# A change to a kernel

A Trainium2 kernel in Tile. Each change is traced through the code before it is run; then its result is given, and at the end why.

## The inputs

From the reference program:

~~~python
D_MODEL = 1024
BATCH = 1
SEQ = 512
DEPTH = 2
GRID_W = 64
CTX_LEN = 256
ROPE_BASE = 10000.0
LN_EPS = 1e-6
RMS_EPS = 1e-6
RET_HEADS = 4
RET_HEAD_DIM = 128
RET_WIDTH = RET_HEADS * RET_HEAD_DIM
RET_CHUNK = 128
MLA_HEADS = 4
MLA_Q_RANK = 384
MLA_KV_RANK = 256
MLA_NOPE = 128
MLA_ROPE = 64
MLA_V = 128
MLA_WIDTH = MLA_HEADS * MLA_V
ATTN_BLOCK = 128
LRU_WIDTH = 512
LRU_BLOCKS = 8
LRU_BLOCK = LRU_WIDTH // LRU_BLOCKS
LRU_C = 8.0
LRU_CONV = 4
SSD_HEADS = 8
SSD_HEAD_DIM = 64
SSD_WIDTH = SSD_HEADS * SSD_HEAD_DIM
SSD_GROUPS = 2
SSD_STATE = 128
SSD_CONV = 4
SSD_CHUNK = 128
SSD_XBC = SSD_WIDTH + 2 * SSD_GROUPS * SSD_STATE
N_BRANCH = 4
BRANCH_WIDTH = 512
D_FF = 2816
FFN_CONV = 3
DEEPNORM_ALPHA = (2 * DEPTH) ** 0.25
DEEPNORM_BETA = (8 * DEPTH) ** -0.25
IN_SPLITS = (N_BRANCH * D_MODEL, RET_WIDTH, RET_WIDTH, RET_WIDTH, RET_WIDTH, MLA_Q_RANK, MLA_KV_RANK, MLA_ROPE, LRU_WIDTH, LRU_WIDTH, SSD_WIDTH, SSD_XBC, 2 * SSD_HEADS)
IN_WIDTH = sum(IN_SPLITS)
~~~

The reference program's inputs, by name, type and shape:

~~~text
x: float32 [1, 512, 1024]
c: float32 [1, 1024]
ctx: float32 [1, 256, 1024]
c_ctx: float32 [1024]
ada_w: float32 [2, 1024, 6144]
ada_b: float32 [2, 6144]
w_in: float32 [2, 1024, 9424]
ret_decay: float32 [2, 2, 4]
ret_gn_w: float32 [2, 512]
ret_gn_b: float32 [2, 512]
mla_q_norm: float32 [2, 384]
mla_w_uq: float32 [2, 384, 768]
mla_kv_norm: float32 [2, 256]
mla_w_ukv: float32 [2, 256, 1024]
lru_conv_w: float32 [2, 4, 512]
lru_conv_b: float32 [2, 512]
lru_gate_w: float32 [2, 2, 2, 8, 64, 64]
lru_gate_b: float32 [2, 2, 2, 512]
lru_lambda: float32 [2, 2, 512]
ssd_conv_w: float32 [2, 4, 1024]
ssd_conv_b: float32 [2, 1024]
ssd_dt_bias: float32 [2, 2, 8]
ssd_a_log: float32 [2, 2, 8]
ssd_d: float32 [2, 8]
ssd_norm_w: float32 [2, 512]
w_branch: float32 [2, 4, 512, 1024]
w_out: float32 [2, 1024, 1024]
ln1_w: float32 [2, 1024]
ln1_b: float32 [2, 1024]
ffn_w_up: float32 [2, 1024, 5632]
ffn_conv_w: float32 [2, 3, 5632]
ffn_conv_b: float32 [2, 5632]
ffn_w_down: float32 [2, 2816, 1024]
ln2_w: float32 [2, 1024]
ln2_b: float32 [2, 1024]
~~~

## The kernel

This version passes the check below. Parts that the changes do not touch are left out, as marked.

~~~python
import numpy as np
import concourse.bass as bass
import concourse.tile as tile
from concourse import mybir
F32 = mybir.dt.float32
F32R = mybir.dt.float32r
AF = mybir.ActivationFunctionType
ALU = mybir.AluOpType
AX = mybir.AxisListType
PSUM = bass.MemoryType.PSUM
DRAM = bass.MemoryType.DRAM
P = 128
D = 1024
DEPTH = 2
SEQ = 512
CTX = 256
T = CTX + SEQ
NT = T // P
D_FF = 2816
NF = D_FF // P
LN_EPS = 1e-6
RMS_EPS = 1e-6
ALPHA = (2 * DEPTH) ** 0.25
RET_SCALE = 128 ** -0.5
MLA_SCALE = 192 ** -0.5
GELU_C = (2.0 / np.pi) ** 0.5
SEG_C = (0, CTX)
SEG_L = (CTX, SEQ)
N_SLOT = 32
N_SLOT_FF = 22
N_HALF = 14
_CO = {}
_n = 0
for _name, _w in (("ident", 128), ("cosr", 256), ("sinr", 256), ("cosm", 128), ("sinm", 128), ("posf", 128), ("posb", 128), ("mu", 128), ("ml", 128), ("rowf", 128), ("rowb", 128), ("col", 2), ("sel", 2)):
    _CO[_name] = (_n, _w)
    _n += _w
NCONST = _n
_PO = {}
_n = 0
for _name, _w in (("gn_w", 4), ("gn_b", 4), ("qn", 3), ("kvn", 2), ("lcw", 16), ("lcb", 4), ("lgb", 16), ("lam", 8), ("scw", 32), ("scb", 8), ("snw", 4), ("fcw", 132), ("fcb", 44)):
    _PO[_name] = (_n, _w)
    _n += _w
NPV = _n
NPR = 48
TCOPT = dict(schedule_with_timeline_sim=True)
def MARK(nc, name):
    pass
def trunk(tc, xin, cc, const, pv, pr, rows, ada_b, ada_w, w_in, w_uq, w_ukv, w_lg, w_br, w_out, w_up, w_dn, out):
    nc = tc.nc
    uid = [0]
    def nm(p):
        uid[0] += 1
        return f"{p}{uid[0]}"
    from contextlib import ExitStack
    with ExitStack() as ctx:
        E = ctx.enter_context
        cp = E(tc.tile_pool(name="cp", bufs=1))
        lp = E(tc.tile_pool(name="lp", bufs=1))
        sm = E(tc.tile_pool(name="sm", bufs=4))
        tp = E(tc.tile_pool(name="tp", bufs=4))
        wp = E(tc.tile_pool(name="wp", bufs=3))
        hp = E(tc.tile_pool(name="hp", bufs=16))
        cur = []
        dp = E(tc.tile_pool(name="dp", bufs=1, space=DRAM))
        pg = E(tc.tile_pool(name="pg", bufs=4, space=PSUM))
        pc = E(tc.tile_pool(name="pc", bufs=4, space=PSUM))
        act, dve, pool, pe, sy = nc.scalar, nc.vector, nc.gpsimd, nc.tensor, nc.sync
        def S(dt=F32, w=T):
            return cur[-1].tile([P, w], dt, tag="q" if w == 512 and len(cur) == 2 else "s", name=nm("s"), **({"bufs": N_HALF} if w == 512 and len(cur) == 2 else {}))
        def G():
            return pg.tile([P, 512], F32, tag="g", name=nm("g"))
        def C():
            return pc.tile([P, 512], F32, tag="c", name=nm("c"))
        def small(n, tag="sm", dt=F32):
            return sm.tile([P, n], dt, tag=tag, name=nm(tag))
        def T256(dt=F32, tag="t"):
            return tp.tile([P, 256], dt, tag=tag, name=nm("t"), bufs=3 if tag == "t" else 4)
        def tt(o, a, b, op):
            dve.tensor_tensor(out=o, in0=a, in1=b, op=op)
        def ts(o, a, s1, op0, s2=None, op1=None):
            if s2 is None:
                dve.tensor_scalar(out=o, in0=a, scalar1=s1, scalar2=None, op0=op0)
            else:
                dve.tensor_scalar(out=o, in0=a, scalar1=s1, scalar2=s2, op0=op0, op1=op1)
        def stt(o, a, s, b, op0, op1):
            dve.scalar_tensor_tensor(out=o, in0=a, scalar=s, in1=b, op0=op0, op1=op1)
        MUL, ADD, SUB, MAX, MIN = ALU.mult, ALU.add, ALU.subtract, ALU.max, ALU.min
        cst = cp.tile([P, NCONST], F32, name="cst")
        sy.dma_start(out=cst, in_=const)
        def K(name):
            o, w = _CO[name]
            return cst[:, o:o + w]
        ident = K("ident")
        cosr = K("cosr").rearrange("p (a o b) -> p a o b", a=4, o=1)
        sinr = K("sinr").rearrange("p (a o b) -> p a o b", a=4, o=1)
        cosm = K("cosm").rearrange("p (a o b) -> p a o b", a=4, o=1)
        sinm = K("sinm").rearrange("p (a o b) -> p a o b", a=4, o=1)
        identr = cp.tile([16, 16], F32R, name="identr")
        act.copy(identr, ident[0:16, 0:16])
        nhalf = cp.tile([P, 16], F32, name="nhalf")
        dve.memset(nhalf, -0.5)
        def rpow(o, a):
            pool.tensor_tensor(out=o, in0=a, in1=nhalf[:, 0:a.shape[-1]], op=ALU.pow)
        def unit(ap, f=1024, shape=None):
            with tc.high_priority():
                raw = wp.tile([P, 1024], F32, tag="wr", name=nm("wr"))
                sy.dma_start(out=raw[:, 0:f], in_=ap[:, 0:f])
                hi = wp.tile([P, 1024], F32R, tag="wh", name=nm("wh"))
                act.copy(hi[:, 0:f], raw[:, 0:f])
                lo = wp.tile([P, 1024], F32R, tag="wl", name=nm("wl"))
                tt(lo[:, 0:f], raw[:, 0:f], hi[:, 0:f].bitcast(F32), SUB)
            if shape is None:
                return hi, lo
            a, b = shape
            return (hi[:, 0:f].rearrange("p (a b) -> p a b", a=a), lo[:, 0:f].rearrange("p (a b) -> p a b", a=a))
        def split(src, hi, lo):
            act.copy(hi, src)
            tt(lo, src, hi.bitcast(F32), SUB)
        def mm3(o, sh, sl, mh, ml, start, stop):
            pe.matmul(o, lhsT=sh, rhs=mh, start=start, stop=False)
            pe.matmul(o, lhsT=sh, rhs=ml, start=False, stop=False)
            pe.matmul(o, lhsT=sl, rhs=mh, start=False, stop=stop)
        def fm(wh, wl, nk, x, segs):
            res = []
            for off, n in segs:
                ps = G()
                for k in range(nk):
                    xh, xl = x[k]
                    mm3(ps[:, 0:n], wh[:, k, :], wl[:, k, :], xh[:, off:off + n], xl[:, off:off + n], k == 0, k == nk - 1)
                res.append((ps, off, n))
            return res
        def tm(units, cols, x, pairs):
            ps = {p: G().rearrange("p (a b) -> p a b", a=2) for p in pairs}
            nk_all = sum(n for _, n in units)
            k = 0
            for (wh, wl), n in units:
                for kk in range(n):
                    xh, xl = x[k]
                    for p in pairs:
                        for a in range(2):
                            t0 = (2 * p + a) * P
                            o = ps[p][:, a, 0:cols]
                            sh, sl = xh[:, t0:t0 + P], xl[:, t0:t0 + P]
                            wkh, wkl = wh[:, kk, :], wl[:, kk, :]
                            first = k == 0 and a == 0
                            last = k == nk_all - 1 and a == 1
                            pe.matmul(o, lhsT=sh, rhs=wkh, start=first, stop=False, skip_group_check=True)
                            pe.matmul(o, lhsT=sl, rhs=wkh, start=False, stop=False, skip_group_check=True)
                            pe.matmul(o, lhsT=sh, rhs=wkl, start=False, stop=last, skip_group_check=True)
                    k += 1
            return ps
        def log1p_of(o, u, n):
            w = S()
            d, r, s, s2, h = (w[:, i * n:(i + 1) * n] for i in range(5))
            ts(d, u, 2.0, ADD)
            dve.reciprocal(r, d)
            tt(s, u, r, MUL)
            tt(s2, s, s, MUL)
            ts(h, s2, 2.0 / 17.0, MUL, 2.0 / 15.0, ADD)
            for k in (13, 11, 9, 7, 5, 3, 1):
                tt(h, h, s2, MUL)
                ts(h, h, 2.0 / k, ADD)
            tt(o, h, s, MUL)
        def exp_negabs(o, x, n):
            stt(o, x, -1.0, x, MUL, MIN)
            act.activation(out=o, in_=o, func=AF.Exp)
        cct = cp.tile([P, 16], F32, name="cct")
        sy.dma_start(out=cct, in_=cc)
        cth = small(16, "cth")
        act.activation(out=cth, in_=cct, func=AF.Tanh, scale=0.5)
        stt(cth, cth, 1.0, cct, ADD, MUL)
        sc = cp.tile([P, 8, 4], F32R, name="sc")
        c3 = cth.rearrange("p (a b) -> p a b", a=8)
        act.activation(out=sc[:, :, 0:2], in_=c3, func=AF.Copy, scale=0.5)
        stt(sc[:, :, 2:4], c3, 0.5, sc[:, :, 0:2].bitcast(F32), MUL, SUB)
        modc = [cp.tile([P, 4, 2, 8], F32, name=f"modc{l}") for l in range(DEPTH)]
        modr = [dp.tile([2, 2, 2, 512], F32, name=f"modr{l}") for l in range(DEPTH)]
        sel = K("sel")
        MODV = {0: 0, 1: 1, 3: 2, 4: 3}
        def ada_block(l, b):
            r5 = sm.tile([5, 512], F32, tag="row", name=nm("r5"), bufs=2)
            sy.dma_start(out=r5[4:5, :], in_=ada_b[l:l + 1, b * 512:(b + 1) * 512])
            ps = G()
            for u in range(4):
                wh, wl = unit(ada_w[l, b, u], shape=(2, 512))
                for kk in range(2):
                    k = 2 * u + kk
                    pe.matmul(ps[0:4, :], lhsT=sc[:, k, :], rhs=wh[:, kk, :], start=k == 0, stop=False)
                    pe.matmul(ps[0:4, :], lhsT=sc[:, k, :], rhs=wl[:, kk, :], start=False, stop=k == 7)
                yield
            act.copy(r5[0:4, :], ps[0:4, :])
            vec, half = b // 2, b % 2
            p2 = C()
            if vec in MODV:
                for j in range(4):
                    pe.matmul(p2[:, 2 * j:2 * j + 2], lhsT=r5[:, j * P:(j + 1) * P], rhs=sel[0:5, :], start=j == 0, stop=j == 3, skip_group_check=True)
                o = modc[l][:, MODV[vec], :, 4 * half:4 * half + 4]
                i = p2[:, 0:8].rearrange("p (j s) -> p s j", s=2)
                if vec in (1, 4):
                    ts(o, i, 1.0, ADD)
                else:
                    dve.tensor_copy(o, i)
            else:
                pe.matmul(p2[0:2, :], lhsT=sel[0:5, :], rhs=r5, start=True, stop=True)
                g2 = sm.tile([2, 512], F32, tag="row", name=nm("g2"), bufs=2)
                act.copy(g2, p2[0:2, :])
                sy.dma_start(out=modr[l][0 if vec == 2 else 1, :, half, :], in_=g2)
            yield
        def ada_all(l, blocks):
            for b in blocks:
                yield from ada_block(l, b)
        def drain(g, n=10 ** 9):
            for _ in range(n):
                if next(g, "end") == "end":
                    return
        def ln_stats(halves, eps=LN_EPS):
            st = sm.tile([P, 2, 6], F32, tag="st", name=nm("st"))
            for i, h in enumerate(halves):
                dve.bn_stats(st[:, i, :], h)
            mv = small(2, "mv")
            dve.bn_aggr(mv, st)
            rs = small(2, "rs")
            ts(rs[:, 0:1], mv[:, 1:2], eps, ADD)
            rpow(rs[:, 1:2], rs[:, 0:1])
            return mv[:, 0:1], rs[:, 1:2]
        def to_hT(l, which, pair, xh, hT):
            strm = 1 if pair == 0 else 0
            t0 = 2 * pair * P
            mc = modc[l]
            for kp in range(4):
                ps = C().rearrange("p (k a b) -> p k a b", k=2, a=2)
                for k2 in range(2):
                    k = 2 * kp + k2
                    for a in range(2):
                        pe.transpose(ps[:, k2, a, :], xh[a][k // 4][:, (k % 4) * P:(k % 4 + 1) * P], ident)
                for k2 in range(2):
                    k = 2 * kp + k2
                    tmp = T256()
                    ts(tmp, ps[:, k2, :, :].rearrange("p a b -> p (a b)"), mc[:, 2 * which + 1, strm, k:k + 1], MUL, mc[:, 2 * which, strm, k:k + 1], ADD)
                    split(tmp, hT[k][0][:, t0:t0 + 256], hT[k][1][:, t0:t0 + 256])
        def new_hT():
            return [(hp.tile([P, T], F32R, tag="h", name=nm("hh")), hp.tile([P, T], F32R, tag="h", name=nm("hl"))) for _ in range(8)]
        def normalise(halves, dst):
            mu, rs = ln_stats(halves)
            for h, d in zip(halves, dst):
                ts(d, h, mu, SUB, rs, MUL)
        def load_gate(l, which, s):
            bc = {}
            for h in range(2):
                bc["g", s, h] = S(w=512)
                sy.dma_start(out=bc["g", s, h], in_=modr[l][which, s, h:h + 1, :].to_broadcast([P, 512]))
            return bc
        def load_bc(l, which):
            bc = load_gate(l, which, 0)
            for i, n in enumerate("wb"):
                for h in range(2):
                    t = S(w=512)
                    sy.dma_start(out=t, in_=rows[l, 2 * which + i:2 * which + i + 1, 512 * h:512 * (h + 1)].to_broadcast([P, 512]))
                    bc[n, h] = t
            return bc
# ... lines 261 to 285 left out
        def tm_wide(units, nk, xsl):
            ps = [[G(), G()] for _ in range(2)]
            for k in range(nk):
                wh, wl = units(k)
                x = xsl(k)
                for a in range(2):
                    xh, xl = x[a]
                    for h in range(2):
                        cs = slice(512 * h, 512 * (h + 1))
                        pe.matmul(ps[a][h], lhsT=xh, rhs=wh[:, cs], start=k == 0, stop=False)
                        pe.matmul(ps[a][h], lhsT=xl, rhs=wh[:, cs], start=False, stop=False)
                        pe.matmul(ps[a][h], lhsT=xh, rhs=wl[:, cs], start=False, stop=k == nk - 1)
            return ps
        def conv(ps, dst, wcol, bcol, taps):
            left = (taps - 1) // 2
            for p, off, n in ps:
                act.activation(out=dst[:, off:off + n], in_=p[:, 0:n], func=AF.Identity, bias=bcol, scale=wcol(left))
                for k in range(taps):
                    s = k - left
                    if s == 0:
                        continue
                    a, b = max(0, -s), n - max(0, s)
                    stt(dst[:, off + a:off + b], p[:, a + s:b + s], wcol(k), dst[:, off + a:off + b], MUL, ADD)
        def layer_prep(l):
            q = {}
            v = lp.tile([P, NPV], F32, tag="pv", name=nm("pv"))
            sy.dma_start(out=v, in_=pv[l])
            r = lp.tile([P, NPR], F32, tag="pr", name=nm("pr"))
            sy.dma_start(out=r, in_=pr[l:l + 1, :].to_broadcast([P, NPR]))
            def V(name, a=0, b=None):
                o, w = _PO[name]
                return v[:, o + a:o + (w if b is None else b)]
# ... lines 318 to 325 left out
            lg = lp.tile([P, 8], F32, tag="lgr", name=nm("lgr"))
# ... lines 327 to 330 left out
            l4 = lp.tile([P, 16], F32, tag="l4", name=nm("l4"))
# ... lines 332 to 334 left out
            gb = lp.tile([P, 16], F32, tag="gb", name=nm("gb"))
# ... lines 336 to 338 left out
            gn = lp.tile([P, 8], F32, tag="gn", name=nm("gn"))
# ... lines 340 to 342 left out
            scw = lp.tile([P, 40], F32, tag="scw", name=nm("scw"))
# ... lines 344 to 346 left out
            fcg = lp.tile([P, 88], F32, tag="fcg", name=nm("fcg"))
# ... lines 348 to 351 left out
            a = lp.tile([P, 1, 16], F32, tag="sa", name=nm("sa"))
# ... lines 353 to 357 left out
        def retention(q, W, hT, full):
# ... lines 359 to 361 left out
            kd = lp.tile([P, 8], F32, tag="kd", name=nm("kd"))
            cd = lp.tile([P, 8], F32, tag="cd", name=nm("cd"))
# ... lines 364 to 378 left out
            V = q["V"]
            vv = {}
            for h in range(4):
                us = [(unit(W(), shape=(4, 256)), 4) for _ in range(2)]
                ps = tm(us, 256, hT, (1, 2, 0))
                qs, ks = S(), S()
                q3 = qs.rearrange("p (a b) -> p a b", a=6)
# ... lines 386 to 390 left out
                if h % 2 == 0:
                    us = [(unit(W(), shape=(4, 256)), 4) for _ in range(2)]
                    ps = tm(us, 256, hT, (1, 2, 0))
                    for j in range(2):
                        t = S()
# ... lines 396 to 399 left out
                wh, wl = unit(W(), shape=(8, 128))
                gps = fm(wh, wl, 8, hT, [SEG_L] + ([SEG_C] if full else []))
                gs = S()
                for p, off, n in gps:
# ... lines 404 to 433 left out
                for d, order, vs in ((0, (0, 1, 2, 3, 4, 5), vf), (1, (1, 0, 5, 4, 3, 2), vb)):
# ... lines 435 to 437 left out
                    for i, c in enumerate(order[:-1]):
                        if i % 4 == 0:
                            kv = C()
                        o = kv[:, (i % 4) * P:(i % 4 + 1) * P]
                        pe.matmul(o, lhsT=k3[:, c, :], rhs=vs[:, c * P:(c + 1) * P], start=True, stop=True)
                        nxt = order[i + 1]
                        if i == 0:
# ... lines 445 to 449 left out
                mv = sm.tile([P, 6, 2], F32, tag="mvr", name=nm("mvr"))
                rs = sm.tile([P, 2, 6], F32, tag="rsr", name=nm("rsr"))
                for c0, cn in ((2, 4),) + (((0, 2),) if full else ()):
                    ps = C()
                    for c in range(cn):
                        cs = slice((c0 + c) * P, (c0 + c + 1) * P)
                        pe.matmul(ps[:, c * P:(c + 1) * P], lhsT=kT[:, cs], rhs=qT[:, cs], start=True, stop=True)
                    g = S(w=512).rearrange("p (a b) -> p a b", a=4)
                    tt(g[:, 0:cn, :], ps[:, 0:cn * P].rearrange("p (a b) -> p a b", a=cn), dm[:, h:h + 1, :].to_broadcast([P, cn, P]), MUL)
# ... lines 459 to 488 left out
        def mla_proj(q, W, hT, full):
            V = q["V"]
            dt = lp.tile([P, 6, 16], F32, tag="dt", name=nm("dt"))
# ... lines 492 to 497 left out
            us = [(unit(W(), shape=(4, 256)), 4) for _ in range(2)]
            ps = tm(us, 256, hT, qp)
            for p in qp:
                act.copy(a[p][:, :, 0:256], ps[p])
            us = [(unit(W(), 832, shape=(4, 208)), 4) for _ in range(2)]
            ps = tm(us, 208, hT, (1, 2, 0))
            for p in (1, 2, 0):
                if p in qp:
                    act.copy(a[p][:, :, 256:384], ps[p][:, :, 0:P])
                act.copy(b[p][:, :, 256:320], ps[p][:, :, P:192])
                dve.tensor_copy(dt[:, 2 * p:2 * p + 2, :], ps[p][:, :, 192:208])
            us = [(unit(W(), shape=(4, 256)), 4) for _ in range(2)]
            ps = tm(us, 256, hT, (1, 2, 0))
            for p in (1, 2, 0):
                act.copy(b[p][:, :, 0:256], ps[p])
            ss = sm.tile([P, 3, 12], F32, tag="ss", name=nm("ss"))
# ... lines 514 to 547 left out
            for p in (1, 2, 0):
# ... lines 549 to 568 left out
                act.copy(kB[:, 2 * p * P:(2 * p + 2) * P], ps[:, 256:512])
            return lat, (kA, kB), dt
        def mla_core(q, WQ, WK, lat, kr, full):
            outs = []
# ... lines 573 to 629 left out
            for h in range(4):
# ... lines 631 to 633 left out
                for grp in ((2, 3, 4, 5),) + (((0, 1),) if full else ()):
                    ops = C()
                    for gi, t in enumerate(grp):
# ... lines 637 to 640 left out
                        for i, (off, n) in enumerate(ksegs):
                            ps = G()
                            pe.matmul(ps[:, 0:n], lhsT=qn[h][:, qs], rhs=kn[h][:, off:off + n], start=True, stop=False)
                            pe.matmul(ps[:, 0:n], lhsT=q_r[:, qs], rhs=k_r[:, off:off + n], start=False, stop=True)
                            dve.tensor_reduce(out=mx[:, i:i + 1], in_=ps[:, 0:n], axis=AX.X, op=MAX)
                            sps.append((ps, off, n))
# ... lines 647 to 677 left out
        def lru(q, W, WG, hT, full):
            V = q["V"]
            outs = []
            lo_ = 0 if full else CTX
            osl = slice(lo_, T)
            gm = None
            for f in range(4):
                wh, wl = unit(W(), shape=(8, 128))
                ps = fm(wh, wl, 8, hT, [SEG_C, SEG_L])
                u = S()
                conv(ps, u, lambda k: V("lcw", 4 * k + f, 4 * k + f + 1), V("lcb", f, f + 1), 4)
                wh, wl = unit(W(), shape=(8, 128))
                gps = fm(wh, wl, 8, hT, ([SEG_C] if full else []) + [SEG_L])
                gg, t = S(), S()
                for p, off, n in gps:
                    act.copy(gg[:, off:off + n], p[:, 0:n])
                act.activation(out=t[:, osl], in_=gg[:, osl], func=AF.Square)
                ts(t[:, osl], t[:, osl], 0.044715, MUL, 1.0, ADD)
                tt(t[:, osl], t[:, osl], gg[:, osl], MUL)
                act.activation(out=t[:, osl], in_=t[:, osl], func=AF.Tanh, scale=GELU_C)
                stt(gg[:, osl], t[:, osl], 1.0, gg[:, osl], ADD, MUL)
                if f % 2 == 0:
                    gm = wp.tile([P, 1024], F32, tag="wr", name=nm("wg"))
                    sy.dma_start(out=gm, in_=WG(f // 2))
                g4 = gm.rearrange("p (a b) -> p a b", a=8)
                hh = []
                for d in range(2):
                    t0, t1, a_, = S(), S(), S()
                    for g, dst in ((0, t0), (1, t1)):
                        i = 4 * (f % 2) + 2 * d + g
                        j = 8 * d + 4 * g + f
                        for off, n in (SEG_C, SEG_L):
                            z = C()
                            pe.matmul(z[:, 0:n], lhsT=g4[:, i, :], rhs=u[:, off:off + n], start=True, stop=True)
                            act.activation(out=dst[:, off:off + n], in_=z[:, 0:n], func=AF.Tanh, scale=0.5, bias=q["gb"][:, j:j + 1])
                    c = 4 * d + f
                    nsp, psp = q["l4"][:, c:c + 1], q["l4"][:, 8 + c:9 + c]
                    act.activation(out=a_, in_=t0, func=AF.Exp, scale=nsp, bias=nsp)
                    act.activation(out=t0, in_=t0, func=AF.Tanh, scale=psp, bias=psp)
                    s = S()
                    tt(s, a_, a_, MUL)
                    stt(s, s, 1.0, t0, ADD, MUL)
                    act.activation(out=s, in_=s, func=AF.Sqrt, scale=0.25)
                    stt(t1, t1, 1.0, u, ADD, MUL)
                    tt(s, s, t1, MUL)
                    h_ = S()
                    if d == 0:
                        dve.tensor_tensor_scan(out=h_, data0=a_, data1=s, initial=0.0, op0=MUL, op1=ADD)
                    else:
                        dve.tensor_tensor_scan(out=h_[:, 0:CTX][:, ::-1], data0=a_[:, 0:CTX][:, ::-1], data1=s[:, 0:CTX][:, ::-1], initial=0.0, op0=MUL, op1=ADD)
                        dve.tensor_tensor_scan(out=h_[:, CTX:T][:, ::-1], data0=a_[:, CTX:T][:, ::-1], data1=s[:, CTX:T][:, ::-1], initial=h_[:, 0:1], op0=MUL, op1=ADD)
                    hh.append(h_)
                tt(hh[0][:, osl], hh[0][:, osl], hh[1][:, osl], ADD)
                stt(gg[:, osl], hh[0][:, osl], 0.5, gg[:, osl], MUL, MUL)
                oT = (S(F32R), S(F32R))
                split(gg[:, osl], oT[0][:, osl], oT[1][:, osl])
                outs.append(oT)
            return outs
        def ssd(q, W, hT, dt, full):
            V = q["V"]
            qch = list(range(6)) if full else [2, 3, 4, 5]
            dtt = lp.tile([P, 6, 16, 1], F32, tag="dtt", name=nm("dtt"))
# ... lines 740 to 742 left out
            x3 = x.rearrange("p (c x) -> p c x", c=6)
            tt(x3, dt, q["dtb"].rearrange("p (o x) -> p o x", o=1).to_broadcast([P, 6, 16]), ADD)
            exp_negabs(e, x, 96)
            log1p_of(lgp, e, 96)
# ... lines 747 to 749 left out
            ps = C()[:, 0:96].rearrange("p (c x) -> p c x", c=6)
            pe.matmul(ps[:, :, 0:8], lhsT=K("mu"), rhs=dA3[:, :, 0:8], start=True, stop=True)
            pe.matmul(ps[:, :, 8:16], lhsT=K("ml"), rhs=dA3[:, :, 8:16], start=True, stop=True)
            ac = lp.tile([P, 6, 16], F32, tag="ac", name=nm("ac"))
            dve.tensor_copy(ac, ps)
            ps = C()[:, 0:96].rearrange("p (c x) -> p c x", c=6)
            pe.matmul(ps[:, :, 0:8], lhsT=ident[:, P - 1:P].to_broadcast([P, P]), rhs=ac[:, :, 0:8], start=True, stop=True)
            pe.matmul(ps[:, :, 8:16], lhsT=ident[:, 0:1].to_broadcast([P, P]), rhs=ac[:, :, 8:16], start=True, stop=True)
            cdec = lp.tile([P, 6, 16, 1], F32, tag="cdec", name=nm("cdec"))
            wst = lp.tile([P, 6, 16, 1], F32, tag="wst", name=nm("wst"))
            eac = lp.tile([P, 6, 16, 1], F32, tag="eac", name=nm("eac"))
# ... lines 761 to 766 left out
            acT = (sm.tile([16, T], F32R, tag="row", name=nm("acTh"), bufs=2), sm.tile([16, T], F32R, tag="row", name=nm("acTl"), bufs=2))
# ... lines 768 to 776 left out
            for g in range(2):
                def xbc(i, segs):
                    wh, wl = unit(W(), shape=(8, 128))
                    ps = fm(wh, wl, 8, hT, segs)
                    u, t = S(), S()
                    conv(ps, u, lambda k: scw[:, 8 * k + i:8 * k + i + 1], scw[:, 32 + i:33 + i], 4)
                    sl = slice(segs[0][0], T)
                    act.activation(out=t[:, sl], in_=u[:, sl], func=AF.Tanh)
                    stt(u[:, sl], t[:, sl], 1.0, u[:, sl], ADD, MUL)
                    return u
# ... lines 787 to 796 left out
                for c0, cn in ((2, 4),) + (((0, 2),) if full else ()):
                    ps = C()
                    for c in range(cn):
                        cs = slice((c0 + c) * P, (c0 + c + 1) * P)
                        pe.matmul(ps[:, c * P:(c + 1) * P], lhsT=bT[:, cs], rhs=cT[:, cs], start=True, stop=True)
                    for d, mk in ((0, "mu"), (1, "ml")):
                        tt(cb[d][:, c0:c0 + cn, :], ps[:, 0:cn * P].rearrange("p (a b) -> p a b", a=cn), K(mk).rearrange("p (o b) -> p o b", o=1).to_broadcast([P, cn, P]), MUL)
# ... lines 804 to 812 left out
                for d, order in ((0, (0, 1, 2, 3, 4, 5)), (1, (1, 0, 5, 4, 3, 2))):
# ... lines 814 to 816 left out
                    for i, c in enumerate(order[:-1]):
                        xw = T256()
                        tt(xw.rearrange("p (h b) -> p h b", h=4), xt[c // 3][:, c % 3, :].rearrange("p (h b) -> p h b", h=4), wst[:, c, h0:h0 + 4, :].to_broadcast([P, 4, 64]), MUL)
                        ps = C()
                        pe.matmul(ps[:, 0:256], lhsT=bt[:, c, :], rhs=xw, start=True, stop=True)
                        nx = order[i + 1]
                        dst = sd[nx // 3][:, nx % 3, :]
# ... lines 824 to 831 left out
                for hl in range(4):
# ... lines 833 to 836 left out
                    for d in range(2):
# ... lines 838 to 840 left out
                        L = S()
                        L3 = L.rearrange("p (a b) -> p a b", a=6)
                        for off, n in [SEG_L] + ([SEG_C] if full else []):
                            ps = C()
                            lt = identr[:, col:col + 1].to_broadcast([16, P])
                            pe.matmul(ps[:, 0:n], lhsT=lt, rhs=acT[0][:, off:off + n], start=True, stop=False)
                            pe.matmul(ps[:, 0:n], lhsT=lt, rhs=acT[1][:, off:off + n], start=False, stop=True)
                            for c in range(off // P, (off + n) // P):
                                ts(L3[:, c, :], ps[:, c * P - off:(c + 1) * P - off], ac[:, c, col:col + 1], SUB, 0.0, MIN)
# ... lines 850 to 854 left out
                    for c in qch:
                        pe.matmul(ps[:, c, :], lhsT=gm[0][:, c, :], rhs=xd[:, 0, c, :], start=True, stop=False)
                        pe.matmul(ps[:, c, :], lhsT=gm[1][:, c, :], rhs=xd[:, 1, c, :], start=False, stop=True)
                    for s_ in range(2):
                        c0 = max(3 * s_, qch[0])
                        a_, b_ = c0 - 3 * s_, 3
                        stt(y[s_][:, a_:b_, hc], xt[s_][:, a_:b_, hc], q["dskip"][:, h:h + 1], ps[:, c0:3 * s_ + 3, :], MUL, ADD)
                for c in qch:
                    ps = C()
                    ds = [d for d, z in ((0, 0), (1, 1)) if c != z]
                    for j, d in enumerate(ds):
                        pe.matmul(ps[:, j * 256:(j + 1) * 256], lhsT=cT[:, c * P:(c + 1) * P], rhs=st[d][c // 3][:, c % 3, :], start=True, stop=True)
                    yc = y[c // 3][:, c % 3, :]
                    for j, d in enumerate(ds):
                        h0 = 8 * d + 4 * g
                        t = T256()
                        tt(t.rearrange("p (h b) -> p h b", h=4), ps[:, j * 256:(j + 1) * 256].rearrange("p (h b) -> p h b", h=4), eac[:, c, h0:h0 + 4, :].to_broadcast([P, 4, 64]), MUL)
                        tt(yc, yc, t, ADD)
            ss = sm.tile([P, 4, 6], F32, tag="ssz", name=nm("ssz"))
            qp = (1, 2, 0) if full else (1, 2)
            for g in range(2):
                us = [(unit(W(), shape=(4, 256)), 4) for _ in range(2)]
                zp = tm(us, 256, hT, qp)
                for p in qp:
                    z = S(w=512)
                    zf = zp[p].rearrange("p a b -> p (a b)")
                    act.activation(out=z, in_=zf, func=AF.Tanh, scale=0.5)
                    stt(z, z, 1.0, zf, ADD, MUL)
                    for t in range(2):
                        c = 2 * p + t
                        yc = ys[g][c // 3][:, c % 3, :]
                        tt(yc, yc, z[:, t * 256:(t + 1) * 256], MUL)
                        act.activation(out=z[:, t * 256:(t + 1) * 256], in_=yc, func=AF.Square, accum_out=ss[:, g, c:c + 1])
            c0 = qch[0]
            tt(ss[:, 2, c0:], ss[:, 0, c0:], ss[:, 1, c0:], ADD)
            ts(ss[:, 2, c0:], ss[:, 2, c0:], 1.0 / 512, MUL, 4.0 * RMS_EPS, ADD)
            rpow(ss[:, 3, c0:], ss[:, 2, c0:])
            outs = []
            for g in range(2):
                for c in qch:
                    yc = ys[g][c // 3][:, c % 3, :]
                    ts(yc, yc, ss[:, 3, c:c + 1], MUL)
                for i in range(2):
                    f = 2 * g + i
                    oT = (S(F32R), S(F32R))
                    w = V("snw", f, f + 1)
                    for c0, cn in ((2, 4),) + (((0, 2),) if full else ()):
                        ps = C()
                        for c in range(cn):
                            pe.transpose(ps[:, c * P:(c + 1) * P], ys[g][(c0 + c) // 3][:, (c0 + c) % 3, i * P:(i + 1) * P], ident)
                        cs = slice(c0 * P, (c0 + cn) * P)
                        act.activation(out=oT[0][:, cs], in_=ps[:, 0:cn * P], func=AF.Copy, scale=w)
                        stt(oT[1][:, cs], ps[:, 0:cn * P], w, oT[0][:, cs].bitcast(F32), MUL, SUB)
                    outs.append(oT)
            return outs
        def merge(WG, WB, hT, bo, acc, first, last, full):
            allsl = slice(0 if full else CTX, T)
            segs = [SEG_L] + ([SEG_C] if full else [])
            bw = None
            for f in range(8):
                drain(ada_rest, 3)
                wh, wl = unit(WG(f), shape=(8, 128))
                gp = fm(wh, wl, 8, hT, segs)
                if f % 2 == 0:
                    bw = unit(WB(f // 2), shape=(8, 128))
                o = 4 * (f % 2)
                bp = fm(bw[0][:, o:o + 4, :], bw[1][:, o:o + 4, :], 4, bo, segs)
                t = S()
                for (p, off, n), (b, _, _) in zip(gp, bp):
                    sl = slice(off, off + n)
                    act.activation(out=t[:, sl], in_=p[:, 0:n], func=AF.Tanh, scale=0.5)
                    stt(t[:, sl], t[:, sl], 1.0, b[:, 0:n], ADD, MUL)
                if first:
                    acc.append(dp.tile([P, T], F32, name=nm("acc")))
                else:
                    r = S()
                    sy.dma_start(out=r[:, allsl], in_=acc[f][:, allsl])
                    tt(t[:, allsl], t[:, allsl], r[:, allsl], ADD)
                if last:
                    hi, lo = S(F32R), S(F32R)
                    act.activation(out=hi[:, allsl], in_=t[:, allsl], func=AF.Copy, scale=0.5)
                    stt(lo[:, allsl], t[:, allsl], 0.5, hi[:, allsl].bitcast(F32), MUL, SUB)
                    acc[f] = (hi, lo)
                else:
                    sy.dma_start(out=acc[f][:, allsl], in_=t[:, allsl])
        def phase(n):
            cur[:] = [None] * (n - 1) + [None]
            cm = tc.tile_pool(name=nm("ph"), bufs=(N_SLOT, N_SLOT_FF)[n - 1], reuse_waits="tile")
            cur[-1] = cm.__enter__()
            return cm
        ph = phase(1)
        res = [xin[t * P:(t + 1) * P, :] for t in range(NT)]
        prep = layer_prep(0)
        xin_sb = {}
        hT = new_hT()
        def first_pair(pair):
            xs = []
            for a in range(2):
                hs = []
                for h in range(2):
                    t = S(w=512)
                    sy.dma_start(out=t, in_=res[2 * pair + a][:, 512 * h:512 * (h + 1)])
                    hs.append(t)
                normalise(hs, hs)
                xs.append(hs)
            return xs
        first = {p: first_pair(p) for p in range(3)}
        drain(ada_all(0, (2, 3, 0, 1)))
        for p in (1, 2, 0):
            to_hT(0, 0, p, first[p], hT)
        ada_rest = ada_all(0, (4, 5, 8, 9, 6, 7, 10, 11))
        for l in range(DEPTH):
            full = l < DEPTH - 1
            pairs = (1, 2, 0) if full else (1, 2)
            wi = [0]
            def W():
                wi[0] += 1
                return w_in[l, wi[0] - 1]
            def WGate(b):
                return lambda f: w_in[l, 42 + 8 * b + f]
            def WBr(b):
                return lambda u: w_br[l, b, u]
            acc = []
            MARK(nc, f"ret{l}")
            ro = retention(prep, W, hT, full)
            MARK(nc, f"mlaproj{l}")
            lat, kr, dt = mla_proj(prep, W, hT, full)
            MARK(nc, f"merge0{l}")
            merge(WGate(0), WBr(0), hT, ro, acc, True, False, full)
            MARK(nc, f"mlacore{l}")
            mo = mla_core(prep, lambda u: w_uq[l, u], lambda u: w_ukv[l, u], lat, kr, full)
            MARK(nc, f"merge1{l}")
            merge(WGate(1), WBr(1), hT, mo, acc, False, False, full)
            MARK(nc, f"ssd{l}")
            so = ssd(prep, W, hT, dt, full)
            MARK(nc, f"merge3{l}")
            merge(WGate(3), WBr(3), hT, so, acc, False, False, full)
            MARK(nc, f"lru{l}")
            lo_ = lru(prep, W, lambda u: w_lg[l, u], hT, full)
            MARK(nc, f"merge2{l}")
            merge(WGate(2), WBr(2), hT, lo_, acc, False, True, full)
            MARK(nc, f"wout{l}")
            sl = slice(0 if full else CTX, T)
            aT = acc
            bc = load_bc(l, 0)
            hT2 = new_hT()
            mid = [None] * NT
            ada_next = ada_all(l + 1, (2, 3, 0, 1, 4, 5, 8, 9, 6, 7, 10, 11)) if full else iter(())
            for p in pairs:
                if p == 0:
                    bc.update(load_gate(l, 0, 1))
                for a in range(2):
                    mid[2 * p + a] = dp.tile([P, D], F32, name=nm("mid"))
                ps = tm_wide(lambda k: unit(w_out[l, k]), 8, lambda k: [(aT[k][0][:, (2 * p + a) * P:(2 * p + a + 1) * P], aT[k][1][:, (2 * p + a) * P:(2 * p + a + 1) * P]) for a in range(2)])
                to_hT(l, 1, p, post_norm(p, ps, res, bc, mid, True), hT2)
            MARK(nc, f"up{l}")
            ph.__exit__(None, None, None)
            ph = phase(2)
            V = prep["V"]
            segs = [SEG_L] + ([SEG_C] if full else [])
            sv = []
            for i in range(NF):
                v = S()
                sv.append(v)
                gs = []
                for j in range(2):
                    wh, wl = unit(w_up[l, 2 * i + j], shape=(8, 128))
                    for p, off, n in fm(wh, wl, 8, hT2, segs):
                        if j == 0:
                            g = S(w=512)
                            conv([(p, 0, n)], g, lambda k: prep["fcg"][:, 22 * k + i:22 * k + i + 1], prep["fcg"][:, 66 + i:67 + i], 3)
                            t = S(w=512)
                            act.activation(out=t[:, 0:n], in_=g[:, 0:n], func=AF.Tanh)
                            stt(g[:, 0:n], t[:, 0:n], 1.0, g[:, 0:n], ADD, MUL)
                            gs.append(g)
                        else:
                            conv([(p, off, n)], v, lambda k: V("fcw", 66 + 22 * k + i, 67 + 22 * k + i), V("fcb", 22 + i, 23 + i), 3)
                            tt(v[:, off:off + n], gs.pop(0)[:, 0:n], v[:, off:off + n], MUL)
                    drain(ada_next, 2)
            drain(ada_next)
            MARK(nc, f"down{l}")
            bc = load_bc(l, 1)
            new = [None] * NT
            if full:
                hT = new_hT()
            for p in pairs:
                if p == 0:
                    bc.update(load_gate(l, 1, 1))
                for a in range(2):
                    t = 2 * p + a
                    new[t] = dp.tile([P, D], F32, name=nm("new")) if full else out[(t - 2) * P:(t - 1) * P, :]
                def xsl(k):
                    with tc.high_priority():
                        hi, lo = T256(F32R, "v"), T256(F32R, "v")
                        split(sv[k][:, 2 * p * P:(2 * p + 2) * P], hi, lo)
                    return [(hi[:, a * P:(a + 1) * P], lo[:, a * P:(a + 1) * P]) for a in range(2)]
                ps = tm_wide(lambda k: unit(w_dn[l, k]), NF, xsl)
                xs = post_norm(p, ps, mid, bc, new, full)
                if full:
                    to_hT(l + 1, 0, p, xs, hT)
            res = new
            ph.__exit__(None, None, None)
            MARK(nc, "prep")
            if full:
                ph = phase(1)
                prep = layer_prep(l + 1)
def _tables():
    f = np.float32
    c = np.zeros((P, NCONST), f)
    def put(name, a):
        o, w = _CO[name]
        c[:a.shape[0], o:o + w] = a
    i = np.arange(P)
    put("ident", np.eye(P, dtype=f))
    for dim, cn, sn in ((128, "cosr", "sinr"), (64, "cosm", "sinm")):
        q = dim // 4
        inv = (f(10000.0) ** (-np.arange(q, dtype=f) / f(q))).astype(f)
        t = np.arange(SEQ)
        ang = np.concatenate([(t // 64).astype(f)[:, None] * inv, (t % 64).astype(f)[:, None] * inv], -1).astype(f)
        for n, a in ((cn, np.cos(ang)), (sn, np.sin(ang))):
            put(n, a.reshape(4, P, 2 * q).transpose(1, 0, 2).reshape(P, -1))
    d = i[None, :] - i[:, None]
    put("posf", np.maximum(d, 0))
    put("posb", np.maximum(-d, 0))
    put("mu", d >= 0)
    put("ml", d <= 0)
    put("rowf", np.repeat((i + 1)[None, :], P, 0))
    put("rowb", np.repeat((P - i)[None, :], P, 0))
    put("col", np.stack([P - 1 - i, i], 1))
    put("sel", np.array([[1, 0], [0, 1], [1, 0], [0, 1], [1, 1]], f))
    return c
def _pack(inputs):
    a = {k: np.asarray(v) for k, v in inputs.items()}
    L = DEPTH
    r = {}
    def kt(w, cols):
        w = w[:, cols]
        return w.reshape(w.shape[0] // P, P, -1).transpose(1, 0, 2)
    def fl(x):
        return np.ascontiguousarray(x).reshape(P, -1)
    def pad(x):
        o = np.zeros((P, 1024), np.float32)
        o[:, :x.shape[1]] = x
        return o
# ... lines 1099 to 1103 left out
    def col(x):
        return np.moveaxis(x.reshape(*x.shape[:-1], -1, P), -1, 0).reshape(P, -1)
    pvs, prs, ws = [], [], {k: [] for k in ("ada_w", "w_in", "w_uq", "w_ukv", "w_lg", "w_br", "w_out", "w_up", "w_dn")}
    for l in range(L):
        g = {k: v[l] for k, v in a.items() if k not in ("x", "c", "ctx", "c_ctx")}
# ... lines 1109 to 1113 left out
        def fmu(c0):
            us.append(fl(kt(wi, ar(c0, c0 + P))))
        def tmu(cols):
            m = kt(wi, cols)
            for u in range(2):
                us.append(pad(fl(m[:, 4 * u:4 * u + 4])))
# ... lines 1120 to 1150 left out
        lg = lg.reshape(2, 8, P, P).transpose(0, 2, 1, 3).reshape(2, P, 1024)
        ws["w_lg"].append(lg)
        ws["w_br"].append(np.stack([np.stack([fl(np.concatenate([kt(g["w_branch"][b], (2 * u + j) * P + ar(P)) for j in range(2)], 1)) for u in range(4)]) for b in range(4)]))
        ws["w_out"].append(g["w_out"].reshape(8, P, 1024))
# ... lines 1155 to 1163 left out
_ORDER = ["xin", "cc", "const", "pv", "pr", "rows", "ada_b", "ada_w", "w_in", "w_uq", "w_ukv", "w_lg", "w_br", "w_out", "w_up", "w_dn"]
def kernel(**inputs):
    import concourse.bacc as bacc
    from concourse.bass_utils import run_bass_kernel_spmd
    nc = bacc.Bacc("TRN2", target_bir_lowering=False, num_devices=1)
    packed = _pack(inputs)
    arrays, args = {}, []
    for name in _ORDER:
        x = np.ascontiguousarray(packed[name])
        arrays[f"in_{name}_dram"] = x
        args.append(nc.dram_tensor(f"in_{name}_dram", x.shape, mybir.dt.from_np(x.dtype), kind="ExternalInput").ap())
    args.append(nc.dram_tensor("out_0_dram", (SEQ, D), F32, kind="ExternalOutput").ap())
    with tile.TileContext(nc) as tc:
        trunk(tc, *args)
    r = run_bass_kernel_spmd(nc, [arrays], core_ids=[0])
    return r.results[0]["out_0_dram"].reshape(1, SEQ, D)
~~~

## The check

Each version is built for the chip and then run in the instruction-level simulator with its race detector on. The run must end, and the outputs must be finite and agree with the reference within bounds. A version can fail by a data race, a semaphore race, a deadlock, NaN or inf, wrong values, a read of memory that it has not written, or a refusal by the build. The simulator fills memory that was never written with NaN and refuses most reads of bytes that still belong to an earlier tile. Tile gives a tile its slot at its first write; tiles of one tag take their slots in the order in which the code first writes them, while other ready work may be reordered; a deadlock over slots is found when the kernel is built.

## Change 1, to the kernel above

~~~diff
--- before.py
+++ after.py
@@ -42,7 +42,7 @@
     _n += _w
 NPV = _n
 NPR = 48
-TCOPT = dict(schedule_with_timeline_sim=True)
+TCOPT = dict(schedule_with_timeline_sim=False)
 def MARK(nc, name):
     pass
 def trunk(tc, xin, cc, const, pv, pr, rows, ada_b, ada_w, w_in, w_uq, w_ukv, w_lg, w_br, w_out, w_up, w_dn, out):
@@ -102,7 +102,7 @@
         def rpow(o, a):
             pool.tensor_tensor(out=o, in0=a, in1=nhalf[:, 0:a.shape[-1]], op=ALU.pow)
         def unit(ap, f=1024, shape=None):
-            with tc.high_priority():
+            with tc.high_priority(offset=300):
                 raw = wp.tile([P, 1024], F32, tag="wr", name=nm("wr"))
                 sy.dma_start(out=raw[:, 0:f], in_=ap[:, 0:f])
                 hi = wp.tile([P, 1024], F32R, tag="wh", name=nm("wh"))
@@ -187,7 +187,6 @@
                     k = 2 * u + kk
                     pe.matmul(ps[0:4, :], lhsT=sc[:, k, :], rhs=wh[:, kk, :], start=k == 0, stop=False)
                     pe.matmul(ps[0:4, :], lhsT=sc[:, k, :], rhs=wl[:, kk, :], start=False, stop=k == 7)
-                yield
             act.copy(r5[0:4, :], ps[0:4, :])
             vec, half = b // 2, b % 2
             p2 = C()
@@ -205,10 +204,10 @@
                 g2 = sm.tile([2, 512], F32, tag="row", name=nm("g2"), bufs=2)
                 act.copy(g2, p2[0:2, :])
                 sy.dma_start(out=modr[l][0 if vec == 2 else 1, :, half, :], in_=g2)
-            yield
         def ada_all(l, blocks):
             for b in blocks:
-                yield from ada_block(l, b)
+                ada_block(l, b)
+                yield
         def drain(g, n=10 ** 9):
             for _ in range(n):
                 if next(g, "end") == "end":
@@ -912,7 +911,7 @@
             segs = [SEG_L] + ([SEG_C] if full else [])
             bw = None
             for f in range(8):
-                drain(ada_rest, 3)
+                drain(ada_rest, 1)
                 wh, wl = unit(WG(f), shape=(8, 128))
                 gp = fm(wh, wl, 8, hT, segs)
                 if f % 2 == 0:
@@ -962,7 +961,8 @@
         drain(ada_all(0, (2, 3, 0, 1)))
         for p in (1, 2, 0):
             to_hT(0, 0, p, first[p], hT)
-        ada_rest = ada_all(0, (4, 5, 8, 9, 6, 7, 10, 11))
+        from itertools import chain
+        ada_rest = chain(ada_all(0, (4, 5, 8, 9, 6, 7, 10, 11)), ada_all(1, (2, 3, 0, 1, 4, 5, 8, 9, 6, 7, 10, 11)))
         for l in range(DEPTH):
             full = l < DEPTH - 1
             pairs = (1, 2, 0) if full else (1, 2)
@@ -983,14 +983,14 @@
             merge(WGate(0), WBr(0), hT, ro, acc, True, False, full)
             MARK(nc, f"mlacore{l}")
             mo = mla_core(prep, lambda u: w_uq[l, u], lambda u: w_ukv[l, u], lat, kr, full)
+            MARK(nc, f"ssd{l}")
+            so = ssd(prep, W, hT, dt, full)
             MARK(nc, f"merge1{l}")
             merge(WGate(1), WBr(1), hT, mo, acc, False, False, full)
-            MARK(nc, f"ssd{l}")
-            so = ssd(prep, W, hT, dt, full)
+            MARK(nc, f"lru{l}")
+            lo_ = lru(prep, W, lambda u: w_lg[l, u], hT, full)
             MARK(nc, f"merge3{l}")
             merge(WGate(3), WBr(3), hT, so, acc, False, False, full)
-            MARK(nc, f"lru{l}")
-            lo_ = lru(prep, W, lambda u: w_lg[l, u], hT, full)
             MARK(nc, f"merge2{l}")
             merge(WGate(2), WBr(2), hT, lo_, acc, False, True, full)
             MARK(nc, f"wout{l}")
@@ -999,7 +999,6 @@
             bc = load_bc(l, 0)
             hT2 = new_hT()
             mid = [None] * NT
-            ada_next = ada_all(l + 1, (2, 3, 0, 1, 4, 5, 8, 9, 6, 7, 10, 11)) if full else iter(())
             for p in pairs:
                 if p == 0:
                     bc.update(load_gate(l, 0, 1))
@@ -1030,8 +1029,6 @@
                         else:
                             conv([(p, off, n)], v, lambda k: V("fcw", 66 + 22 * k + i, 67 + 22 * k + i), V("fcb", 22 + i, 23 + i), 3)
                             tt(v[:, off:off + n], gs.pop(0)[:, 0:n], v[:, off:off + n], MUL)
-                    drain(ada_next, 2)
-            drain(ada_next)
             MARK(nc, f"down{l}")
             bc = load_bc(l, 1)
             new = [None] * NT
@@ -1044,7 +1041,7 @@
                     t = 2 * p + a
                     new[t] = dp.tile([P, D], F32, name=nm("new")) if full else out[(t - 2) * P:(t - 1) * P, :]
                 def xsl(k):
-                    with tc.high_priority():
+                    with tc.high_priority(offset=300):
                         hi, lo = T256(F32R, "v"), T256(F32R, "v")
                         split(sv[k][:, 2 * p * P:(2 * p + 2) * P], hi, lo)
                     return [(hi[:, a * P:(a + 1) * P], lo[:, a * P:(a + 1) * P]) for a in range(2)]
~~~

### Trace

1. The hunks, in order.
- `TCOPT`: a flag becomes False. The printed `kernel` opens `tile.TileContext(nc)` without it.
- `unit`: `tc.high_priority(offset=300)`; touches tags "wr", "wh", "wl" (3 slots each).
- `ada_block`: both `yield` lines go; touches one G bank, one or two "row" tiles, `modc`, `modr`.
- `ada_all`: a plain call, then one `yield` per block.
- `merge`: `drain(ada_rest, 1)` in place of 3.
- `ada_rest`: a chain of 8 layer-0 blocks and 12 layer-1 blocks.
- Layer body: `ssd` moves before merge1, and `lru` before merge3. Tag "s" (32 slots) and DRAM `acc` are touched.
- `ada_next` and its two drains go from wout and up.
- `xsl`: offset=300; tag "v" (4 slots).

2. `TCOPT` and the offsets. No printed line reads `TCOPT`. The offset changes only how early the scheduler prefers the load, rounding and subtract. The data chain is still `raw` by DMA, `hi` by ACT, `lo` by DVE, with Tile's tracked dependencies. Whether `high_priority` takes an `offset` keyword is decided inside the builder and no printed line shows it, so a small residue stays open.

3. Is `ada_block` still executed once it has no `yield`? With both yields removed it becomes an ordinary function, and `ada_all` calls it with `ada_block(l, b)`, so its body is traced at that call. Had one `yield` remained, the call would have built an unused generator. The diff removes both: one after the four-unit loop's inner matmuls, one at the end. The initial `drain(ada_all(0, (2, 3, 0, 1)))` runs four blocks and stops at "end". They write `modc[0][:, 1]` (b=2,3) and `modc[0][:, 0]` (b=0,1), which `to_hT(0, 0, ...)` reads.

4. Are all the later blocks done before their readers? Layer 0 has 4 merges of 8 trips, 32 drains, one block each. Merge0 takes trips 1 to 8: blocks 4,5,8,9,6,7,10,11 of layer 0. Merge1 takes 2,3,0,1,4,5,8,9 of layer 1; merge3 (third now) takes 6,7,10,11 on its first four trips. Total 20 of 32. `load_bc(0, 0)` reads `modr[0][0]`, written by b=4,5; the `to_hT(l, 1, ...)` of wout reads `MODV` 2 and 3, written by b=6 to 9. `load_bc(0, 1)` reads `modr[0][1]` from b=10,11. `to_hT(1, 0, ...)` at the end of down reads `modc[1]` from b=2,3,0,1. All precede in trace order. The removed drains in the up phase therefore leave nothing unwritten. In layer 1 the chain is exhausted and `next(g, "end")` returns. `ada_next` has no remaining reader.

5. Could a whole block inside one merge trip block the weight slots? At odd f, `bw` from the even trip still holds one "wh" and one "wl" slot; four ada units and one gate unit follow before `bp` reads `bw`. If slots rotated in strict order, a later unit would wait for `bw`. Tile takes slots from a free pool, so two slots circulate: each ada unit is released by its own two `kk` matmuls, and the gate unit by `gp`. `bw` is not needed for any of them to finish. The "wr" slots empty once `hi` and `lo` are formed. No cycle there.

6. PSUM in the same trip. The ada block takes one G tile, accumulates k=0..7 into `ps[0:4, :]` with `start=k == 0` and `stop=k == 7` on the last matmul, then ACT copies it out. Previously other groups were traced between the units; now none are. `p2` is a C tile; `gp` and `bp` take two G tiles each when full. Each group has its own bank, so the Trainium skill's warning about a first matmul clearing another open group's written bits in the same bank does not bite. G has four banks and the ada one frees on its `act.copy`, before any dependence on `gp`.

7. Tag "row", two slots. A gate block takes `r5`, then `g2`; `g2` is written after the `p2` matmul that reads `r5`, and both fit. The next `r5` frees when those matmuls end. In `ssd`, `acTh` and `acTl` take both slots. Does a drain fall while they live? `ssd` contains no `drain`; merge0's last `g2` (b=11) precedes it and ends with its DMA. Merge1's first `r5` waits for the last `acT` matmul in `ssd`, which needs nothing from merge1. Closed.

8. Weight order. `W()` counts calls. Before, the callers in order were retention, mla_proj, ssd, lru; now the same order, since `merge` uses `WGate` and `WBr` with explicit indices and `mla_core` uses `w_uq` and `w_ukv`. So `ssd` and `lru` still read their own units. `dt` from `mla_proj` is a one-slot lp tile read by `ssd`; no second `dt` is written until layer 1.

9. `acc` order. Merge0 creates the DRAM tiles, merge1 adds, merge3 adds, merge2 adds with `last=True`. These calls keep their relative order, and the flags are unchanged. `so` goes to merge3, `mo` to merge1, `lo_` to merge2. Note that `lo_` inside `lru` is a local name, so nothing is overwritten.

10. Does `ssd` fit with `mo` held? `mo` feeds `merge` as `bo` with 4 contraction tiles, indexed `xh, xl = x[k]`: 4 pairs, 8 "s" slots held from `mla_core` through merge1. The printed lines of `ssd` suggest, for g=1 in the head loop: `ys` 4 tiles (two per group), `xt` 2, `cT` 1, `cb` 2, state `st` 2 directions by 2 halves 4, which makes 13. Per head: `gm` 2 (the `L` tiles), `xd` 1, a possible temporary 1, making about 17. With 8 for `mo`: 25 of 32. Several allocations of `ssd` are in left-out lines, so the total is an estimate. At its end: `ys` 4, `outs` 8, `mo` 8, making 20.

11. Merge1: `mo` 8, `so` 8, `t` and `r`: 18. Then `lru` with `so` held. At f=3, d=1: `outs` 6, `u`, `gg`, the first `h_`, `t0`, `t1`, `a_`, `s`, the second `h_`: 14, plus 8 gives 22. The closing `oT` pair finds slots. Merge3: `so` 8, `lo_` 8, `t`, `r`: 18. Merge2: `lo_` 8 plus up to 16 for the hi/lo results and `t`, `r`: 26, unchanged, because `so` died in merge3.

12. Could reordering create a slot cycle? Tiles of "s" are first written in code order; each holder's last reader lies earlier in code than the tile that needs the slot whenever the live count stays at or below 32, as in steps 10 and 11. `gm` in `lru` holds one "wr" slot over two f trips, leaving two for the units. `hT` is read by all these calls and is replaced only in wout, after merge2.

13. `xsl`: four "v" slots carry hi and lo for two k steps; each pair is freed by its own matmuls in `tm_wide` (partly left out). Only the preference changed.

14. Weighing. No read loses its writer, no accumulation order changes, and weight indices hold. The riskiest new thing is `mo`'s 8 slots alive across `ssd`; the count of about 25 closes under `N_SLOT = 32`, with a margin of seven against unseen allocations. The forecast is a pass, a build-time slot deadlock being the main alternative.

Verdict before the run: it passes the check (chance of passing: 76 in 100).

### Result

The version passed the check.

## Why change 1 passed

A near version deadlocked:

~~~text
DeadlockException: Deadlock detected!
Tile pv2854_16506 (needed by I-16507, InstDMACopy from kernel.py::312) is waiting for a slot of tag 'pv' of pool 'lp' (bufs=1); all of that tag's slots are held by pv3_102.
Tile pr2855_16508 (needed by I-16509, InstDMACopy from kernel.py::314) is waiting for a slot of tag 'pr' of pool 'lp' (bufs=1); all of that tag's slots are held by pr4_104.
Tile acTl912_5290 (needed by I-5296, InstTensorTensor from kernel.py::79) is waiting for a slot of tag 'row' of pool 'sm' (bufs=2); all of that tag's slots are held by acTh911_5289, r5607_3894.
[cut]
~~~

From that version to this one:

~~~diff
--- before.py
+++ after.py
@@ -188,5 +188,4 @@
                     pe.matmul(ps[0:4, :], lhsT=sc[:, k, :], rhs=wh[:, kk, :], start=k == 0, stop=False)
                     pe.matmul(ps[0:4, :], lhsT=sc[:, k, :], rhs=wl[:, kk, :], start=False, stop=k == 7)
-                yield
             act.copy(r5[0:4, :], ps[0:4, :])
             vec, half = b // 2, b % 2
@@ -206,8 +205,8 @@
                 act.copy(g2, p2[0:2, :])
                 sy.dma_start(out=modr[l][0 if vec == 2 else 1, :, half, :], in_=g2)
-            yield
         def ada_all(l, blocks):
             for b in blocks:
-                yield from ada_block(l, b)
+                ada_block(l, b)
+                yield
         def drain(g, n=10 ** 9):
             for _ in range(n):
@@ -913,5 +912,5 @@
             bw = None
             for f in range(8):
-                drain(ada_rest, 3)
+                drain(ada_rest, 1)
                 wh, wl = unit(WG(f), shape=(8, 128))
                 gp = fm(wh, wl, 8, hT, segs)
@@ -963,5 +962,6 @@
         for p in (1, 2, 0):
             to_hT(0, 0, p, first[p], hT)
-        ada_rest = ada_all(0, (4, 5, 8, 9, 6, 7, 10, 11))
+        from itertools import chain
+        ada_rest = chain(ada_all(0, (4, 5, 8, 9, 6, 7, 10, 11)), ada_all(1, (2, 3, 0, 1, 4, 5, 8, 9, 6, 7, 10, 11)))
         for l in range(DEPTH):
             full = l < DEPTH - 1
@@ -1000,5 +1000,4 @@
             hT2 = new_hT()
             mid = [None] * NT
-            ada_next = ada_all(l + 1, (2, 3, 0, 1, 4, 5, 8, 9, 6, 7, 10, 11)) if full else iter(())
             for p in pairs:
                 if p == 0:
@@ -1031,6 +1030,4 @@
                             conv([(p, off, n)], v, lambda k: V("fcw", 66 + 22 * k + i, 67 + 22 * k + i), V("fcb", 22 + i, 23 + i), 3)
                             tt(v[:, off:off + n], gs.pop(0)[:, 0:n], v[:, off:off + n], MUL)
-                    drain(ada_next, 2)
-            drain(ada_next)
             MARK(nc, f"down{l}")
             bc = load_bc(l, 1)
~~~

The most fragile place is tag "row" with `bufs=2`: `ssd`, now traced before merge1, needs both slots for `acTh` and `acTl`. It holds because `ada_block` has no `yield`; `drain(ada_rest, 1)` traces whole blocks, so no `r5` is left half used when a merge ends.

In the near version `yield from ada_block(l, b)` gave five resumptions a block. Merge0's 8 × 3 = 24 finish four blocks (20) and stop the fifth, b=6, at its fourth `yield`, after the DMA into `r5[4:5, :]` and before the `act.copy` and the `p2` matmuls. Those accesses are traced only in merge1, after `ssd`. The message names the result: `acTl912` waits while `acTh911` and `r5607` hold both "row" slots. Likely the cycle closes through tag "c": `p2` is first written after `ssd`'s C tiles, some of whose matmuls read `acT[1]`. The `pv` and `pr` waits likely follow from this.

The kernel before the change had the same yields, but merge1 stood before `ssd`: 24 + 16 = 40 resumptions finished all eight blocks. The rule, from the code and message: a tile left half used by a paused generator keeps its slot until its last accesses, which are traced only when the generator resumes, and so across what is traced next whenever those accesses are ordered behind it, as likely here through tag "c".

On a chip. No chip run of this version is shown, and a pass in the simulator leaves that open.

The trace in hindsight. Step 7 decided it: it put `acTh` and `acTl` on both "row" slots and found no ada block open during `ssd`. It did not say that removing the yields is what ensures this, and step 14 ranked `mo`'s slots as the riskiest instead.

Step 12 is false: "is replaced only in wout". Wout makes `hT2 = new_hT()`; `hT` itself is rebound in down under `if full`. `mla_core` also takes no `hT`. The step's finding survives. Step 13 calls `tm_wide` "partly left out", but it is printed in full; its matmuls are there to read, and that step's finding stands.

Step 10's 25 of 32 rests on left-out allocations and is a guess; the pass shows the slots suffice, not the count. The pass settles step 2's doubt: `high_priority` takes `offset`.

To carry over. When work spread by a generator is interleaved with phases that are then reordered, count its resumptions up to each phase boundary and check which tiles a paused block still holds of a tag that the next phase needs in full.
